# A change to a kernel

A Trainium2 kernel in raw Bass. Each change is traced through the code before it is run; then its result is given, and at the end why.

## The inputs

From the reference program:

~~~python
D_MODEL = 1024
BATCH = 1
SEQ = 512
DEPTH = 1
N_Q_HEADS = 8
N_KV_HEADS = 2
GROUP = N_Q_HEADS // N_KV_HEADS
HEAD_DIM = 64
ROT_DIM = HEAD_DIM // 4
ROPE_THETA = 500000.0
WINDOW = 128
ATTN_BLOCK = 128
ATTN_WIDTH = N_Q_HEADS * HEAD_DIM
KV_WIDTH = N_KV_HEADS * HEAD_DIM
HGRN_HEADS = 4
HGRN_KEY_DIM = 128
HGRN_VAL_DIM = 128
HGRN_KEY_WIDTH = HGRN_HEADS * HGRN_KEY_DIM
HGRN_WIDTH = HGRN_HEADS * HGRN_VAL_DIM
HGRN_CHUNK = 64
IN_SIZES = (ATTN_WIDTH, KV_WIDTH, KV_WIDTH,
            HGRN_KEY_WIDTH, HGRN_KEY_WIDTH, HGRN_WIDTH, HGRN_WIDTH,
            D_MODEL, D_MODEL)
IN_WIDTH = sum(IN_SIZES)
N_GROUPS = 4
EXPERTS_PER_GROUP = 8
N_EXPERTS = N_GROUPS * EXPERTS_PER_GROUP
TOP_K = 2
EXPERT_FF = 512
MOE_BLOCK = 128
NORM_EPS = 1e-6
CHUNK = 64
N_LEFT_CHUNKS = 8
BAND = (N_LEFT_CHUNKS + 1) * CHUNK
D_MIX = D_MODEL
D_ATTN = D_MIX // 2
N_HEADS = D_ATTN // HEAD_DIM
D_POOL = D_MIX - D_ATTN
POOL_WINDOWS = (2, 4, 8, 16)
N_POOL_GROUPS = len(POOL_WINDOWS)
def setup_inputs(seed=0):
    out = dict(first_inputs(seed))
    for name, value in second_inputs(seed + 1).items():
        if name != "x":
            out[name + "_2"] = value
    return out
def setup_inputs(seed=0):
    import zlib
    import numpy as np
    out = dict(_drawn_inputs(seed))
    spreads = {}
    factors = {'q_norm_w': 4.597,
     'k_norm_w': 7.335,
     'attn_sinks': 63.709,
     'hgrn_norm_w': 2.784,
     'b_router_group': 3.224,
     'q_norm_2': 7.971,
     'k_norm_2': 7.968}
    for name, (base, spread) in spreads.items():
        noise = np.random.default_rng([zlib.crc32(name.encode()), seed]).standard_normal(out[name].shape)
        drawn = base * np.exp(spread * noise) if base else spread * noise
        out[name] = __import__('jax').numpy.asarray(drawn.astype(out[name].dtype))
    for name, factor in factors.items():
        out[name] = (out[name] * factor).astype(out[name].dtype)
    return out
~~~

## The kernel

This version passes the check below. Parts that the changes do not touch are left out, as marked.

~~~python
from contextlib import ExitStack
import concourse.bass as bass
from concourse import mybir
ALU = mybir.AluOpType
ACT = mybir.ActivationFunctionType
AX = mybir.AxisListType
F32 = mybir.dt.float32
F32R = mybir.dt.float32r
I32 = mybir.dt.int32
U32 = mybir.dt.uint32
T, D, NB = 512, 1024, 4
EPS = 1e-6
WIN = 64
NE = 32
NP = NE // 2
GP = 4
# ... lines 17 to 30 left out
        self.sem, self.by, self.n, self.at, self.known = sem, by, 0, {}, False
# ... lines 32 to 35 left out
        self.at[key] = self.n
# ... lines 37 to 42 left out
    def wait_ge(self, sig, key):
        v = sig.value(key)
        if self.past.get(id(sig), 0) < v:
            self.past[id(sig)] = v
            self.e.wait_ge(sig.sem, v)
# ... lines 48 to 53 left out
class Banks:
    def __init__(self):
        self.held = [False] * 8
        self.at = 0
        self.lo, self.hi = 0, 8
    def span(self, lo, hi):
        self.lo, self.hi, self.at = lo, hi, lo
    def take(self, n=1):
        for _ in range(16):
            b = self.at
            if b % n == 0 and b + n <= self.hi and not any(self.held[b:b + n]):
                break
            self.at = self.at + 1 if self.at + 1 < self.hi else self.lo
        else:
            raise ValueError("no bank is free")
        self.at = b + n if b + n < self.hi else self.lo
        return self.hold(b, n)
# ... lines 71 to 75 left out
    def give(self, b, n=1):
        for i in range(n):
            self.held[b + i] = False
# ... lines 79 to 84 left out
class Feed:
# ... lines 86 to 105 left out
    def take(self, key):
        u = self.taken
        assert self.units[u].key == key, (self.units[u].key, key)
        self.split_to(u + (1 if self.spread else self.nh))
        self.taken += 1
        return self.first + u
# ... lines 112 to 142 left out
INP = [("qa", 0, 512), ("kv", 512, 768), ("qh", 768, 1280), ("gh", 2304, 2816), ("fh", 1280, 1792), ("ih", 1792, 2304),
# ... lines 144 to 184 left out
def dense(*a):
    for _ in dense_steps(*a):
        pass
def norm_order(S, feed, name, order):
    for tb in order:
# ... lines 190 to 192 left out
def schedule_mixer1(S, p1):
    feed = Feed(S, p1, 0, 2)
    banks = Banks()
# ... lines 196 to 275 left out
        todo = [(h, lv) for h in range(4) for lv in range(8)]
# ... lines 277 to 295 left out
    def branch_a():
        assert ("hg_tail2", 3) in S
        S.append(("z_load", 0))
        yield from dense_steps(S, feed, ("ba", 0), 1, 4)
    main = [dense_steps(S, feed, (n,), 2, 4) for n, _, _ in INP[2:]] + [branch_a()]
    feed.spread = True
    interleave(main, chain(attention(), hgrn()))
    feed.spread = False
    S.append(("r_load",))
    for c in range(2):
        if c:
# ... lines 307 to 315 stand in the diff
        b = banks.take()
        S.append((*step, b))
# ... lines 318 to 329 stand in the diff
        for tb in range(NB):
            for c in range(2):
                one("combine", i, tb, c)
    def slots(i):
        b1 = banks.take()
        banks.give(b1)
        b2 = banks.take()
        banks.give(b2)
        S.append(("slots", i, b1, b2))
    def down(i):
# ... lines 340 to 352 stand in the diff
            combine(i - 1)
        else:
            for q in range(GP):
                slots(q)
            S.append(("choose", 1))
        one("turn_h", i)
        if i:
            next_group(i, g, more, one, slots)
        down(i)
        if not i:
            next_group(i, g, more, one, slots)
    combine(NP - 1)
def next_group(i, g, more, one, slots):
# ... lines 366 to 377 left out
def schedule_mixer2(S, feed, p4, first4):
    banks = Banks()
# ... lines 380 to 385 left out
    main = [dense_steps(S, feed, ("in2", c), 2, 4) for c in (1, 3, 2)]
    feed.spread = True
# ... lines 388 to 458 left out
def program(nc, I, out):
# ... lines 460 to 465 left out
    def at(name, off, shape, dt=F32):
        n = 4
        for s in shape[1:]:
            n *= s
        o = arena + int(off * KB)
        assert o % 32 == 0 and o + n <= end, (name, off, n, end - arena)
        return nc.alloc_sbuf_tensor_at(name, shape, dt, offset=o)
    with ctx:
# ... lines 474 to 478 left out
        PS = ctx.enter_context(nc.psum_tensor("PS", [128, 8, 512], F32))
# ... lines 480 to 491 left out
        def cst(n):
            o, w = CW[n]
            return C1[:, o:o + w]
        def bc(a, axis, shape):
            return a.unsqueeze(axis).broadcast_to(shape)
        ident, ones = cst("ident"), cst("ones")
# ... lines 498 to 549 left out
        aTh, aTl = at("aTh", 96, [128, 4, T], F32R), at("aTl", 80, [128, 4, T], F32R)
        mTh, mTl = at("mTh", 32, [128, 8, T], F32R), at("mTl", 48, [128, 8, T], F32R)
        zr = [[at(f"zr{c}{i}", o[i // 4] + 2 * (i % 4), [128, 512]) for i in range(8)]
              for c, o in enumerate(((40, 56), (112, 120)))]
        n2b = at("n2b", 128, [128, D])
        WR = at("WR", 29, [128, 8, 36])
        BR = at("BR", 30.25, [128, 36])
        hn = at("hn", 32, [128, NB, D])
        hnT = at("hnT", 48, [128, 8, T])
        hnh, hnl = at("hnh", 64, [128, NB, D], F32R), at("hnl", 80, [128, NB, D], F32R)
        Lg = at("Lg", 104, [128, 4, 36])
        OU = at("OU", 133, [128, 256], F32R)
        RT = at("RT", 105, [128, 1600])
        M = at("M", 31, [128, 4, 32], F32R)
        WE = at("WE", 132, [128, 256])
        rkm = WE[:, 0:128].rearrange("p (b e) -> p b e", b=4)
        we = WE[:, 128:256].rearrange("p (b e) -> p b e", b=4)
        SE = at("SE", 96, [128, NB, 2 * GP, WIN], F32R)
        XG = [at(f"XG{i}", 32 + 16 * i, [128, 8, GP * 128]) for i in range(2)]
        YH, YL = at("YH", 104, [128, 2, 512], F32R), at("YL", 108, [128, 2, 512], F32R)
        ST = [at(f"ST{i}", 112 + 2 * i, [128, NB, 128], F32R) for i in range(6)]
        SG, HF, HT = (at(n, 124 + 2 * i, [128, 4, 128]) for i, n in enumerate(("SG", "HF", "HT")))
# ... lines 572 to 577 left out
        lg, le = Lg[:, :, 0:4], Lg[:, :, 4:36].rearrange("p b (g j) -> p b g j", g=4)
# ... lines 579 to 583 left out
        cnt, mxn, stp, pf = rt(32), rt(1), rt(8), rt(1)
# ... lines 585 to 608 left out
        d_first, d_const, d_late, d_out = (sig("d_" + n, 16) for n in ("first", "const", "late", "out"))
# ... lines 610 to 614 left out
        p_norm, a_norm, v_norm = sig("p_turned"), sig("a_norm"), sig("v_norm")
# ... lines 616 to 619 left out
        p_rt, a_rt, v_rt, g_rt = sig("p_route"), sig("a_route"), sig("v_route"), sig("g_route")
# ... lines 621 to 649 left out
        main, again = Moe("", False), Moe("l_", True)
# ... lines 651 to 664 left out
        for j, u in enumerate(p2):
# ... lines 666 to 673 left out
        h4 = [[(p_m2, ("wo2", 0, j // 2, j % 2))] for j in range(4)]
        place(first5, len(p5), raw, hi, lo, h4, [h4[0] + h4[2], h4[1] + h4[3]])
        for u in p1 + p3 + p4 + p5:
# ... lines 677 to 685 stand in the diff
        schedule_ffn(after, feed3, "ffn1", (0, 1, 2, 3))
        schedule_mixer2(after, feed3, p4, first4)
        schedule_ffn(after, Feed(after, p5, first5, 2), "ffn2", (3, 2, 1, 0))
        after.append(("last_load",))
        after.extend(("final", tb) for tb in range(NB))
# ... lines 691 to 696 left out
        def x_ready(port, name, tb):
            if name == "n1":
                port.wait_ge(d_x[tb], 0)
            elif name == "hn":
                port.wait_ge(v_ev, (("wo", 1), tb))
            elif name == "ffn1":
                port.wait_ge(main.v, ("x", NP - 1, tb, 1))
# ... lines 704 to 707 left out
        def normed(port, name, k):
            port.wait_ge(a_norm, (name, "h", k))
            port.wait_ge(v_norm, (name, "l", k))
# ... lines 711 to 738 left out
        def sp_program(sp):
# ... lines 740 to 750 left out
            e.dma_start(C1[:, 128:NC1], I["c_f32"][:, 128:NC1]).then_inc(*d_const(0))
            e.dma_start(M1[:, :], I["c_m1"]).then_inc(*d_const(1))
            e.dma_start(MK[:, :], I["c_mask"]).then_inc(*d_const(2))
# ... lines 754 to 768 left out
            for tb in range(NB):
                sp.wait_ge(v_norm, ("final", "x", tb))
# ... lines 771 to 782 left out
        def pool_split(pool):
            def rest(u):
# ... lines 785 to 789 left out
                pool.e.tensor_tensor(q.lo[:, c:w], q.raw[:, c:w], q.hi[:, c:w].bitcast(F32), ALU.subtract).then_inc(*g_lo(u))
            return rest
        def pool_program(pool):
# ... lines 793 to 805 left out
            def r_load():
                pool.wait_ge(v_hg, ("hTl", 3))
                e.dma_start(n2b[:, :], I["norm2_w"].partition_broadcast(128)[:, 0, :]).then_inc(*d_r(0))
                e.dma_start(WR[:, :, :], I["w_router"]).then_inc(*d_r(1))
                e.dma_start(BR[:, :], I["b_router"].partition_broadcast(128)[:, 0, :]).then_inc(*d_r(2))
# ... lines 811 to 822 left out
            def hg_tail3(h, b):
                gv = gs[:, :, h * 128:h * 128 + 128]
                pool.wait_ge(a_hg, ("gs", 3))
                e.tensor_tensor(gv, gv, bc(HNW[:, :], 1, [128, NB, 128]), ALU.mult).then_inc(*g_hg(("gs", h)))
            def hg_var(h):
                pool.wait_ge(v_hg, ("ho", h))
                pool.wait_ge(a_hg, ("sq", h))
# ... lines 830 to 842 stand in the diff
                if name in todo:
                    todo[name](*a)
            yield
            def m2_load():
                pool.wait_ge(main.p, ("d", NP - 1, 1))
# ... lines 848 to 850 left out
            def m2_bias():
                pool.wait_ge(v_norm, ("n2", "l", 7))
                e.dma_start(Bt[:, :, :], I["rel_tile"]).then_inc(*d_bt(0))
                pool.wait_ge(d_bt, 0)
                e.tensor_tensor(Bt[:, :, 128:256], Bt[:, :, 128:256], bc(cst("cmask"), 1, [128, 8, 128]),
                                ALU.add).then_inc(*g_m2("bias"))
                pool.wait_ge(v_ev, (("ffn1", "d", 1, 1), 3))
                e.memset(up[:, :, 0:16], 0.0).then_inc(*g_m2("up0"))
            def m2_norm(w):
                src = (qn, kn)[w]
                for i in (1, 3):
# ... lines 862 to 864 left out
                    e.tensor_tensor(v, v, bc(QW[:, w, :], 1, [128, 8, 64]), ALU.mult).then_inc(*g_m2(("n2", w, i)))
            def m2_pool():
# ... lines 867 to 872 left out
                for gi in range(4):
                    cur = up[:, gi, :]
                    for k in range(gi + 1):
# ... lines 876 to 881 left out
                        e.tensor_tensor(nx[:, 16:16 + T], cur[:, 16:16 + T], cur[:, 16 - d:16 - d + T],
                                        ALU.add).then_inc(*g_m2(("win", gi, k)))
# ... lines 884 to 887 left out
                    e.tensor_tensor(dd[gi][:, 0:16], cur[:, 16:32], cst("rc16")[:, gi * 16:gi * 16 + 16],
                                    ALU.mult).then_inc(*g_m2(("edge", gi)))
                    pool.wait_ge(g_m2, ("edge", gi))
                    e.tensor_tensor(dd[gi][:, :], dd[gi][:, :], up[:, gi, 16:16 + T], ALU.subtract).then_inc(*g_m2(("dd", gi)))
# ... lines 892 to 897 left out
        def pe_moe(pe, m, freed, todo):
            e = pe.e
            def taken(b):
# ... lines 901 to 913 stand in the diff
                x.then_inc(*m.p(("cols", g, c)))
                freed[b] = [(m.a, ("XG", g, c))]
            def slots_(i, b1, b2):
                q = 2 * (i % GP)
                sv = [SE[:, tb, q:q + 2, :].rearrange("p e s -> p (e s)").bitcast(F32) for tb in range(NB)]
                taken(b1)
                for tb in range(NB):
                    x = e.transpose(PS[:, b1, tb * 128:tb * 128 + 128], sv[tb], ident)
                x.then_inc(*m.p(("ST", i)))
                freed[b1] = [(m.a, ("ST", i))]
                if not m.loop:
                    pe.wait_ge(v_rt, "we")
                taken(b2)
# ... lines 927 to 929 left out
                freed[b2] = [(m.v, ("ws", i, 1))]
            def loaded(kind, i, h):
                u = first_moe + 12 * i + {"g": 0, "u": 4, "d": 8}[kind] + 2 * h
                for q in range(2):
                    pe.wait_ge(m.w[U[u + q].slot], u + q)
                return U[u].raw, U[u + 1].raw
# ... lines 936 to 942 stand in the diff
                    for q in range(2):
                        s = 128 * (i % GP) + 64 * q
                        x = e.matmul(PS[64 * q:64 * q + 64, b, :], XG[(i // GP) % 2][:, k, s:s + 64],
                                     w[q][:, kk * 512:kk * 512 + 512], start=k == 0, stop=k == 7)
                x.then_inc(*m.p((kind, i, h)))
                freed[b] = [(m.a, ("SG", i)) if kind == "g" else (m.v, ("H", i))]
            def turn_h(i, b):
                pe.wait_ge(m.v, ("H", i))
                taken(b)
                for j in range(4):
                    x = e.transpose(PS[:, b, j * 128:j * 128 + 128], HF[:, j, :], ident)
# ... lines 954 to 979 left out
        def pe_program(pe):
            e = pe.e
            freed = {}
            def taken(b):
                for s, k in freed.get(b, ()):
                    pe.wait_ge(s, k)
            def turn(name):
                xs, _, _, _, order = NORMS[name]
                for tb in order:
                    for c in range(8):
                        pe.wait_ge(d_first, 1)
                        pe.wait_ge(v_norm, (name, "x", tb))
# ... lines 992 to 1023 left out
            def ev(key, i):
# ... lines 1025 to 1097 left out
            def hg_state(h, c, bo, b):
# ... lines 1099 to 1104 left out
                if c < 3:
# ... lines 1106 to 1108 left out
                    freed[b] = [(v_hg, ("St", h, c))]
# ... lines 1110 to 1116 left out
            def hg_turn(h, b):
                pe.wait_ge(v_hg, ("hn", h))
                taken(b)
                for c in range(4):
# ... lines 1121 to 1159 stand in the diff
            pe_moe(pe, main, freed, todo)
            for name, *a in before + experts:
                if name in todo:
                    todo[name](*a)
            yield
            def m2_T(w, j, b):
                src = (qn, kn)[w]
                taken(b)
                for i in range(NB):
                    pe.wait_ge(g_m2 if i % 2 else v_m2, ("n2", w, i))
                    x = e.transpose(PS[:, b, i * 128:i * 128 + 128], src[:, i, j * 128:j * 128 + 128], ident)
# ... lines 1171 to 1240 left out
        def act_moe(act, m, todo):
            e = act.e
            def cols(g, c, b):
# ... lines 1244 to 1270 left out
        def act_program(act):
# ... lines 1272 to 1304 left out
            def ev(key, i):
# ... lines 1306 to 1381 left out
            def at_turn(it, kb, b):
# ... lines 1383 to 1385 left out
                e.copy(pTb[it % 2][:, kb, :, :].rearrange("p h q -> p (h q)"), PS[:, b, :]).then_inc(*a_at(("pT", it, kb)))
# ... lines 1387 to 1422 left out
            def hg_tail2(h):
                if h == 3:
# ... lines 1425 to 1428 left out
                    for c in range(4):
                        e.copy(aTh[:, c, :], attnT[:, c, :]).then_inc(*a_hg(("aT", c)))
            def hg_tail3(h, b):
# ... lines 1432 to 1434 left out
                e.copy(KN[:, :, :].rearrange("p c k -> p (c k)"), PS[:, b, 0:384]).then_inc(*a_hg(("KN", h)))
# ... lines 1436 to 1444 left out
                e.activation(hs, hs, ACT.Exp, scale=-0.5).then_inc(*a_hg(("he", h)))
            def hg_turn(h, b):
                act.wait_ge(p_hg, ("hT", h))
# ... lines 1448 to 1463 stand in the diff
                e.activation(e2, e2, ACT.Exp).then_inc(*a_rt("e2"))
            todo = {"norm": norm, "turn": turn, "rope": rope, "bounds": bounds, "ev": ev, "at_square": at_square, "at_qT": at_qT,
                    "at_kT": at_kT, "at_scores": at_scores, "at_turn": at_turn, "at_values": at_values, "hg_gate": hg_gate,
                    "hg_log": hg_log, "hg_scan": hg_scan, "hg_decay": hg_decay, "hg_tail1": hg_tail1, "hg_tail2": hg_tail2,
                    "hg_tail3": hg_tail3, "hg_out": hg_out, "hg_var": hg_var, "hg_turn": hg_turn, "hn": norm_hn,
                    "hn_turn": hn_turn, "hn_split": hn_split, "route": route}
            act_moe(act, main, todo)
            todo["hi"] = rounded
            for name, *a in before + experts:
                if name in todo:
                    todo[name](*((name, *a) if name == "hn" else a))
# ... lines 1475 to 1484 left out
            def m2_T(w, j, b):
                act.wait_ge(p_m2, ("T", w, j))
                e.copy((q2T, k2T)[w][:, j, :], PS[:, b, :]).then_inc(*a_m2(("T", w, j)))
# ... lines 1488 to 1495 left out
            def m2_turn(n, kb, b):
# ... lines 1497 to 1499 left out
                e.copy(P2[n % 2][kb][:, :, :].rearrange("p h q -> p (h q)"), PS[:, b, :]).then_inc(*a_m2(("P", n, kb)))
            def m2_values(n, b):
# ... lines 1502 to 1505 left out
                e.copy(a2h[:, 2 * j:2 * j + 2, q], PS[:, b, 0:256].rearrange("p (c q) -> p c q", c=2)).then_inc(*a_m2(("ah", n)))
# ... lines 1507 to 1523 left out
        def dve_moe(dve, m, todo):
            e = dve.e
            def choose(g):
                if m.loop:
# ... lines 1528 to 1539 stand in the diff
                    dve.wait_ge(m.v, ("YL", i - 8, 1))
                for q in range(2):
                    e.tensor_copy(ws[64 * q:64 * q + 64, i % 8:i % 8 + 1],
                                  PS[64 * q:64 * q + 64, b2, q:q + 1]).then_inc(*m.v(("ws", i, q)))
            def hidden(i, bg, bu):
                dve.wait_ge(m.a, ("SG", i))
                dve.wait_ge(m.p, ("u", i, 1))
                if i:
                    dve.wait_ge(m.p, ("HT", i - 1))
                e.tensor_tensor(HF[:, :, :], SG[:, :, :].rearrange("p j f -> p (j f)").rearrange("p (f j) -> p j f", j=4),
                                PS[:, bu, :].rearrange("p (f j) -> p j f", j=4), ALU.mult).then_inc(*m.v(("H", i)))
            def down(i, b):
                for h in range(2):
                    dve.wait_ge(m.a, ("YH", i, h))
                    e.scalar_tensor_tensor(out=YL[:, h, :], in0=PS[:, b + h, :], scalar=ws[:, i % 8:i % 8 + 1],
                                           in1=YH[:, h, :].bitcast(F32), op0=ALU.mult, op1=ALU.subtract).then_inc(*m.v(("YL", i, h)))
            def combine(i, tb, c, b):
                v = x_sb[:, tb, c * 512:c * 512 + 512]
                dve.wait_ge(m.p, ("back", i, tb, c))
                if i:
# ... lines 1560 to 1566 stand in the diff
                q = U[u]
                c = q.cut
                dve.wait_ge(a_hi, u)
                e.tensor_tensor(q.lo[:, 0:c], q.raw[:, 0:c], q.hi[:, 0:c].bitcast(F32), ALU.subtract).then_inc(*v_lo(u))
            def norm_dve(name, tb):
                c = slice(tb, tb + 1)
                dve.wait_ge(a_norm, (name, "sq", tb))
                e.tensor_scalar(ms4[:, c], ss4[:, c], 1.0 / D, EPS, ALU.mult, ALU.add).then_inc(*v_norm((name, "ms", tb)))
                dve.wait_ge(a_norm, (name, "sd", tb))
                e.reciprocal(rs4[:, c], sd4[:, c]).then_inc(*v_norm((name, "rs", tb)))
                dve.wait_ge(v_norm, (name, "rs", tb))
            def norm(name, tb):
                norm_dve(name, tb)
                e.tensor_scalar(NORMS[name][0][:, tb, :], x_sb[:, tb, :], rs4[:, tb:tb + 1], None,
                                ALU.mult).then_inc(*v_norm((name, "x", tb)))
            def turn(name):
                _, wcol, th, tl, _ = NORMS[name]
                for c in range(8):
                    dve.wait_ge(a_norm, (name, "h", c))
                    e.scalar_tensor_tensor(out=tl[:, c, :], in0=PS[:, c, :], scalar=wcol[:, c:c + 1], in1=th[:, c, :].bitcast(F32),
                                           op0=ALU.mult, op1=ALU.subtract).then_inc(*v_norm((name, "l", c)))
            def rope():
                dve.wait_ge(d_const, 5)
# ... lines 1590 to 1599 left out
                for q, cc in enumerate((-6.28125, -0.0019350051879882812, -3.0199159819567876e-07)):
                    dve.wait_ge(v_at, ("cw", q - 1))
                    e.scalar_tensor_tensor(out=ANG[:, :, :], in0=KF[:, :, :], scalar=cc, in1=ANG[:, :, :], op0=ALU.mult,
                                           op1=ALU.add).then_inc(*v_at(("cw", q)))
                dve.wait_ge(v_at, ("cw", 2))
                e.tensor_scalar(SN[:, :, :], ANG[:, :, :], 3.1415925, -3.1415925, ALU.min, ALU.max).then_inc(*v_at("sin"))
                e.tensor_scalar(CS[:, :, :], ANG[:, :, :], 1.5707963267948966, None, ALU.add).then_inc(*v_at("cs"))
# ... lines 1607 to 1610 left out
                e.tensor_tensor(CS[:, :, :], CS[:, :, :], KF[:, :, :], ALU.add).then_inc(*v_at("cs2"))
                dve.wait_ge(v_at, "cs2")
                e.tensor_scalar(CS[:, :, :], CS[:, :, :], 3.1415925, -3.1415925, ALU.min, ALU.max).then_inc(*v_at("cos"))
            def bounds():
                e.tensor_tensor(lm, l0, l1, ALU.max).then_inc(*v_at("lm"))
                dve.wait_ge(v_at, "lm")
                e.tensor_tensor(le0, l0, lm, ALU.subtract).then_inc(*v_at("le0"))
                e.tensor_tensor(le1, l1, lm, ALU.subtract).then_inc(*v_at("le1"))
                dve.wait_ge(a_at, "le0")
                dve.wait_ge(a_at, "le1")
                e.tensor_tensor(lsum, le0, le1, ALU.add).then_inc(*v_at("lsum"))
# ... lines 1622 to 1626 left out
                e.tensor_scalar(oml, lb, -1.0, 1.0, ALU.mult, ALU.add).then_inc(*v_at("oml"))
            def ev(key, i):
# ... lines 1629 to 1783 left out
            def hg_tail1(h):
# ... lines 1785 to 1789 left out
                e.tensor_tensor(TK[:, :].rearrange("p (n w) -> p n w", w=128), bv, bv[:, :, 127:128].broadcast_to([128, 4, 128]),
                                ALU.subtract).then_inc(*v_hg(("TK", h)))
            def hg_tail2(h):
                dve.wait_ge(a_hg, ("QB", h))
                e.tensor_tensor(QB[:, :], QB[:, :], qh[:, h, :], ALU.mult).then_inc(*v_hg(("QB", h)))
                if h == 3:
                    dve.wait_ge(p_hg, ("pr", 3, 7))
                    for c in range(4):
                        dve.wait_ge(a_hg, ("aT", c))
                        e.tensor_tensor(aTl[:, c, :], attnT[:, c, :], aTh[:, c, :].bitcast(F32),
                                        ALU.subtract).then_inc(*v_hg(("aTl", c)))
            def hg_state(h, c, bo, b):
# ... lines 1802 to 1808 left out
                else:
                    dve.wait_ge(a_hg, ("eb", h))
                    dve.wait_ge(v_hg, ("St", h, c - 1))
                    e.scalar_tensor_tensor(out=St[:, :], in0=St[:, :], scalar=eb[:, c:c + 1], in1=PS[:, b, 0:128], op0=ALU.mult,
                                           op1=ALU.add).then_inc(*v_hg(("St", h, c)))
# ... lines 1814 to 1816 left out
            def hg_var(h):
                hs = hss[:, 4 * h:4 * h + 4]
                dve.wait_ge(a_hg, ("sq", h))
                e.tensor_reduce(hs, TK[:, :].rearrange("p (c v) -> p c v", c=4), AX.X, ALU.add).then_inc(*v_hg(("hs", h)))
                dve.wait_ge(v_hg, ("hs", h))
                e.tensor_scalar(hs, hs, 1.0 / 128, EPS, ALU.mult, ALU.add).then_inc(*v_hg(("ms", h)))
            def hg_scale(h):
                dve.wait_ge(g_hg, ("hg", h))
                dve.wait_ge(a_hg, ("he", h))
                e.tensor_tensor(ho[:, h, :, :], ho[:, h, :, :], bc(hss[:, 4 * h:4 * h + 4], 2, [128, NB, 128]),
                                ALU.mult).then_inc(*v_hg(("hn", h)))
            def hg_turn(h, b):
                dve.wait_ge(a_hg, ("hTh", h))
                e.tensor_tensor(hTl[:, h, :], PS[:, b, :], hTh[:, h, :].bitcast(F32), ALU.subtract).then_inc(*v_hg(("hTl", h)))
            def norm_hn(tb):
                norm_dve("hn", tb)
# ... lines 1833 to 1846 stand in the diff
                dve.wait_ge(v_rt, (n, "max"))
                e.tensor_tensor(eq, v, bc(m, 2, full), ALU.is_equal).then_inc(*v_rt((n, "eq")))
                dve.wait_ge(v_rt, (n, "eq"))
                e.tensor_tensor(eq, eq, bc(dec, 1, full), ALU.mult).then_inc(*v_rt((n, "order")))
                dve.wait_ge(v_rt, (n, "order"))
# ... lines 1852 to 1862 stand in the diff
                dve.wait_ge(v_rt, "ls")
                e.tensor_reduce(lsel, ls.rearrange("p b g j -> p b j g"), AX.X, ALU.add).then_inc(*v_rt("lsel"))
                dve.wait_ge(v_rt, "lsel")
                first_max("1", lsel, 8, dec8, m1, o1, top1)
                dve.wait_ge(v_rt, ("1", "one"))
                e.scalar_tensor_tensor(out=l2, in0=o1, scalar=-3e38, in1=lsel, op0=ALU.mult, op1=ALU.add).then_inc(*v_rt("l2"))
                dve.wait_ge(v_rt, "l2")
                first_max("2", l2, 8, dec8, m2, o2, top2)
                dve.wait_ge(v_rt, ("2", "one"))
                for k, o in enumerate((o1, o2)):
                    e.tensor_tensor(OO[k], bc(g1h, 3, [128, 4, 4, 8]), bc(o, 2, [128, 4, 4, 8]), ALU.mult).then_inc(*v_rt(("O", k)))
# ... lines 1874 to 1885 stand in the diff
                dve.wait_ge(v_rt, "gsum")
                e.reciprocal(gsum, gsum).then_inc(*v_rt("pg"))
                e.tensor_tensor(e2, m2, m1, ALU.subtract).then_inc(*v_rt("e2"))
                dve.wait_ge(a_rt, "e2")
                e.tensor_scalar(den, e2, 1.0, None, ALU.add).then_inc(*v_rt("den"))
# ... lines 1891 to 1896 left out
                e.tensor_reduce(mxn, cnt, AX.X, ALU.max).then_inc(*v_rt("mxn"))
                dve.wait_ge(v_rt, "mxn")
                e.tensor_scalar(stp, cst("step8"), mxn, None, ALU.is_lt).then_inc(*v_rt("stp"))
                dve.wait_ge(v_rt, "stp")
                e.tensor_reduce(pf, stp, AX.X, ALU.add).then_inc(*v_rt("pf"))
                dve.wait_ge(v_rt, "pf")
                e.tensor_copy(PI[:, 0:1], pf).then_inc(*v_rt("P"))
                for k in range(2):
                    e.tensor_tensor(Of[k], Of[k], bc(gwv[:, :, k], 2, [128, 4, 32]), ALU.mult).then_inc(*v_rt(("Ow", k)))
                dve.wait_ge(v_rt, ("Ow", 1))
                e.tensor_tensor(we, Of[0], Of[1], ALU.add).then_inc(*v_rt("we"))
            todo = {"norm": norm, "turn": turn, "rope": rope, "bounds": bounds, "ev": ev, "at_square": at_square,
# ... lines 1909 to 1916 stand in the diff
                    todo[name](*a)
            yield
            def m2_norm(w):
                src, qs = (qn, kn)[w], QS2[:, 32 * w:32 * w + 32]
                for i in range(NB):
                    dve.wait_ge(a_m2, ("sq", w, i))
                    dve.wait_ge(d_b, 2)
                    e.tensor_reduce(qs[:, 8 * i:8 * i + 8], s2[0][:, i, :].rearrange("p (h d) -> p h d", h=8), AX.X,
                                    ALU.add).then_inc(*v_m2(("ss", w, i)))
                dve.wait_ge(v_m2, ("ss", w, 3))
                e.tensor_scalar(qs, qs, 1.0 / 64, EPS, ALU.mult, ALU.add).then_inc(*v_m2(("ms", w)))
# ... lines 1928 to 1930 left out
                for i in range(NB):
                    v = src[:, i, :].rearrange("p (h d) -> p h d", h=8)
                    e.tensor_tensor(v, v, bc(qs[:, 8 * i:8 * i + 8], 2, [128, 8, 64]), ALU.mult).then_inc(*v_m2(("n1", w, i)))
                    if i % 2 == 0:
                        dve.wait_ge(v_m2, ("n1", w, i))
                        e.tensor_tensor(v, v, bc(QW[:, w, :], 1, [128, 8, 64]), ALU.mult).then_inc(*v_m2(("n2", w, i)))
            def m2_scores(n):
# ... lines 1938 to 1947 left out
                e.scalar_tensor_tensor(out=s[:, :, Wf:W], in0=PS[:, 4:8, Wf:W], scalar=0.125, in1=Bt[:, 4 * j:4 * j + 4, 256 - Wn:256],
                                       op0=ALU.mult, op1=ALU.add).then_inc(*v_m2(("s", n)))
                done = "s"
                if Wf:
                    done = "far"
                    e.scalar_tensor_tensor(out=s[:, :, 0:Wf], in0=PS[:, 4:8, 0:Wf], scalar=0.125,
                                           in1=bc(bfar[:, 4 * j:4 * j + 4], 2, [128, 4, Wf]), op0=ALU.mult,
                                           op1=ALU.add).then_inc(*v_m2(("far", n)))
# ... lines 1956 to 1969 left out
            def m2_values(n, b):
# ... lines 1971 to 1973 left out
                e.tensor_tensor(a2l[:, 2 * j:2 * j + 2, q], PS[:, b, 0:256].rearrange("p (c q) -> p c q", c=2),
                                a2h[:, 2 * j:2 * j + 2, q].bitcast(F32), ALU.subtract).then_inc(*v_m2(("al", n)))
            def m2_pooled(gi, b):
                dve.wait_ge(a_m2, ("pTh", gi))
                e.scalar_tensor_tensor(out=pTl[:, gi, :], in0=PS[:, b, :], scalar=psc[:, gi:gi + 1], in1=pTh[:, gi, :].bitcast(F32),
                                       op0=ALU.mult, op1=ALU.subtract).then_inc(*v_m2(("pTl", gi)))
            def wo2(tb, c, half):
                if half:
                    v = x_sb[:, tb, c * 512:c * 512 + 512]
                    dve.wait_ge(p_m2, ("wo2", tb, c, 1))
                    e.tensor_tensor(v, v, PS[:, c, :], ALU.add).then_inc(*v_m2(("x", tb, c)))
# ... lines 1985 to 2080 left out
def kernel(**inputs):
# ... lines 2082 to 2088 left out
    def cols(n):
# ... lines 2090 to 2107 left out
    I = {n: nc.dram_tensor("in_" + n, a.shape, mybir.dt.from_np(a.dtype), kind="ExternalInput").ap()
         for n, a in arrays.items()}
# ... lines 2110 to 2113 left out
~~~

## The check

Each version is built for the chip and then run in the instruction-level simulator with its race detector on. The run must end, and the outputs must be finite and agree with the reference within bounds. A version can fail by a data race, a semaphore race, a deadlock, NaN or inf, wrong values, a read of memory that it has not written, or a refusal by the build. The simulator fills memory that was never written with NaN and refuses most reads of bytes that still belong to an earlier tile.

## Change 1, to the kernel above

~~~diff
--- before.py
+++ after.py
@@ -307,9 +307,18 @@
             S.append(("z_load", c))
             dense(S, feed, ("ba", c), 1, 4)
         dense(S, feed, ("bh", c), 1, 4)
-    for c in range(2):
-        dense(S, feed, ("wo", c), 2, 4)
+    S.append(("ones",))
+    dense(S, feed, ("wo", 0), 2, 4)
+    last = len(S)
+    dense(S, feed, ("wo", 1), 2, 4)
     assert feed.taken == len(p1)
+    for n, step in enumerate(S[last:]):
+        if step[0] == "ev":
+            i = step[2]
+            at = S.index(step, last) + 1
+            S[at:at] = [("hn", i)] + [("hn_turn", i - 2)] * (i >= 2)
+    S.extend((("logits", 0), ("hn_turn", 2), ("hn_split", 0), ("logits", 1), ("hn_split", 1), ("logits", 2), ("hn_turn", 3),
+              ("hn_split", 2), ("logits", 3), ("hn_split", 3), ("route",)))
 def schedule_moe(S, loop):
     banks = Banks()
     def one(*step):
@@ -318,12 +327,18 @@
         banks.give(b)
     if loop:
         S.append(("choose", 0))
-    else:
-        one("route")
     def product(kind, i):
         b = banks.take()
         for h in range(2):
             S.append(("gu", kind, i, h, b))
+        banks.give(b)
+        return b
+    def first_gate():
+        b = banks.take()
+        for h in range(2):
+            for c in range(5 - 2 * h):
+                one("cols", 0, 5 * h + c)
+            S.append(("gu", "g", 0, h, b))
         banks.give(b)
         return b
     def combine(i):
@@ -340,13 +355,11 @@
         b = banks.take(2)
         S.append(("down", i, b))
         banks.give(b, 2)
-    for c in range(8):
-        one("cols", 0, c)
     for i in range(NP):
         g, more = i // GP, i // GP + 1 < NP // GP
         if i and i % GP == 0 and more:
             S.append(("choose", g + 1))
-        b1 = product("g", i)
+        b1 = product("g", i) if i else first_gate()
         b2 = product("u", i)
         S.append(("hidden", i, b1, b2))
         if i:
@@ -677,9 +690,6 @@
             u.slot = moe_raw.index(u.raw)
         before, experts, experts_again, after = [], [], [], []
         schedule_mixer1(before, p1)
-        norm_before_moe = [("hn", tb) for tb in range(NB)]
-        before.extend(norm_before_moe)
-        before.extend((("hn_turn",), ("logits",), ("hn_split",)))
         schedule_moe(experts, False)
         schedule_moe(experts_again, True)
         feed3 = Feed(after, p3, first3, 2)
@@ -830,13 +840,11 @@
                 pool.wait_ge(g_hg, ("gs", h))
                 e.tensor_tensor(ho[:, h, :, :], ho[:, h, :, :], gs[:, :, h * 128:h * 128 + 128],
                                 ALU.mult).then_inc(*g_hg(("hg", h)))
-            def hn_split():
-                for tb in range(NB):
-                    pool.wait_ge(a_rt, ("hnh", tb))
-                    e.tensor_tensor(hnl[:, tb, :].rearrange("t (k p) -> t k p", k=8),
-                                    hn[:, tb, :].rearrange("t (p k) -> t k p", k=8),
-                                    hnh[:, tb, :].bitcast(F32).rearrange("t (k p) -> t k p", k=8),
-                                    ALU.subtract).then_inc(*g_rt(("hnl", tb)))
+            def hn_split(tb):
+                pool.wait_ge(a_rt, ("hnh", tb))
+                e.tensor_tensor(hnl[:, tb, :].rearrange("t (k p) -> t k p", k=8), hn[:, tb, :].rearrange("t (p k) -> t k p", k=8),
+                                hnh[:, tb, :].bitcast(F32).rearrange("t (k p) -> t k p", k=8),
+                                ALU.subtract).then_inc(*g_rt(("hnl", tb)))
             todo = {"z_load": z_load, "r_load": r_load, "hg_scaled": hg_scaled, "hg_tail2": hg_tail2, "hg_tail3": hg_tail3,
                     "hg_var": hg_var, "hn_split": hn_split, "lo": rest}
             for name, *a in before + experts:
@@ -901,13 +909,12 @@
                 for s, k in freed.get(b, ()):
                     pe.wait_ge(s, k)
             def cols(g, c, b):
-                pe.wait_ge(m.v, ("S", g))
-                if not m.loop:
-                    pe.wait_ge(a_rt, ("hnh", 3))
-                    pe.wait_ge(g_rt, ("hnl", 3))
                 taken(b)
                 f = slice(c * 128, c * 128 + 128)
                 for tb in range(NB):
+                    pe.wait_ge(m.v, ("S", g, tb))
+                    if not m.loop:
+                        pe.wait_ge(g_rt, ("hnl", tb))
                     sv = SE[:, tb, :, :].rearrange("p e s -> p (e s)")
                     e.matmul(PS[:, b, :], hnh[:, tb, f], sv, start=tb == 0, stop=False)
                     x = e.matmul(PS[:, b, :], hnl[:, tb, f], sv, start=False, stop=tb == 3)
@@ -936,7 +943,7 @@
             def gu(kind, i, h, b):
                 if h == 0:
                     taken(b)
-                    pe.wait_ge(m.a, ("XG", i // GP, 7))
+                pe.wait_ge(m.a, ("XG", i // GP, 4 * h + 3))
                 w = loaded(kind, i, h)
                 for kk in range(4):
                     k = 4 * h + kk
@@ -1121,39 +1128,41 @@
                     x = e.transpose(PS[:, b, c * 128:c * 128 + 128], ho[:, h, c, :], ident)
                 x.then_inc(*p_hg(("hT", h)))
                 freed[b] = [(v_hg, ("hTl", h))]
-            def hn_turn():
-                for tb in range(NB):
-                    for c in range(8):
-                        pe.wait_ge(v_norm, ("hn", "x", tb))
-                        if tb == 0:
-                            taken(c)
-                        x = e.transpose(PS[:, c, tb * 128:tb * 128 + 128], hn[:, tb, c * 128:c * 128 + 128], ident)
-                        if tb == 3:
-                            x.then_inc(*p_rt(("hnT", c)))
-                            freed[c] = [(v_rt if c % 2 else a_rt, ("hnT", c))]
-            def logits():
+            def hn_turn(tb):
+                pe.wait_ge(v_norm, ("hn", "x", tb))
+                for g in range(2):
+                    b = 4 + 2 * (tb % 2) + g
+                    taken(b)
+                    for c in range(4):
+                        x = e.transpose(PS[:, b, c * 128:c * 128 + 128], hn[:, tb, (4 * g + c) * 128:(4 * g + c) * 128 + 128], ident)
+                    x.then_inc(*p_rt(("hnT", tb, g)))
+                    freed[b] = [(v_rt if g else a_rt, ("hnT", tb, g))]
+            def logits(tb):
                 pe.wait_ge(d_r, 2)
+                pe.wait_ge(a_rt, ("hnT", tb, 0))
+                pe.wait_ge(v_rt, ("hnT", tb, 1))
+                if tb == 0:
+                    taken(0)
                 for k in range(8):
-                    pe.wait_ge(v_rt if k % 2 else a_rt, ("hnT", k))
-                    for tb in range(NB):
-                        if k == 0:
-                            taken(tb)
-                        x = e.matmul(PS[:, tb, 0:36], hnT[:, k, tb * 128:tb * 128 + 128], WR[:, k, :], start=k == 0, stop=k == 7)
-                        if k == 7:
-                            x.then_inc(*p_rt(("lg", tb)))
-                            freed[tb] = [(v_rt, ("lg", tb))]
-            def route(b):
-                taken(b)
+                    x = e.matmul(PS[:, 0, tb * 36:tb * 36 + 36], hnT[:, k, tb * 128:tb * 128 + 128], WR[:, k, :], start=k == 0,
+                                 stop=k == 7)
+                x.then_inc(*p_rt(("lg", tb)))
+                freed[0] = [(v_rt, "lg")]
+            def route():
                 pe.wait_ge(v_rt, ("ou", 1))
                 pe.wait_ge(v_rt, "M")
-                for tb in range(NB):
-                    for q in range(tb + 1):
-                        x = e.matmul(PS[:, b, tb * 32:tb * 32 + 32], OU[:, 0:128] if q < tb else OU[:, 128:256], M[:, q, :],
-                                     start=q == 0, stop=q == tb)
+                taken(1)
+                e.matmul(PS[:, 1, 0:128], OU[:, 128:256], M[:, :, :].rearrange("p b e -> p (b e)"), start=True, stop=False)
+                for q in range(3):
+                    x = e.matmul(PS[:, 1, 32 * q + 32:128].rearrange("p (b e) -> p b e", e=32), OU[:, 0:128],
+                                 bc(M[:, q, :], 1, [128, 3 - q, 32]), start=False, stop=q == 2)
+                x.then_inc(*p_rt("rank"))
+                taken(2)
                 for q in range(NB):
-                    x = e.matmul(PS[:, b, 128:160], OU[:, 0:128], M[:, q, :], start=q == 0, stop=q == 3)
+                    x = e.matmul(PS[:, 2, 0:32], OU[:, 0:128], M[:, q, :], start=q == 0, stop=q == 3)
                 x.then_inc(*p_rt("count"))
-                freed[b] = [(v_rt, "count")]
+                freed[1] = [(v_rt, "rkm")]
+                freed[2] = [(v_rt, "count")]
             todo = {"turn": turn, "mm": mm, "ev": ev, "at_qT": at_qT, "at_kT": at_kT, "at_scores": at_scores, "at_turn": at_turn,
                     "at_values": at_values, "hg_products": hg_products, "hg_tail3": hg_tail3, "hg_state": hg_state,
                     "hg_turn": hg_turn, "hn_turn": hn_turn, "logits": logits, "route": route}
@@ -1448,16 +1457,15 @@
                 e.copy(hTh[:, h, :], PS[:, b, :]).then_inc(*a_hg(("hTh", h)))
             def norm_hn(name, tb):
                 norm_act("hn", tb, hn)
-            def hn_turn():
-                for c in range(0, 8, 2):
-                    act.wait_ge(p_rt, ("hnT", c))
-                    e.copy(hnT[:, c, :], PS[:, c, :]).then_inc(*a_rt(("hnT", c)))
-            def hn_split():
-                for tb in range(NB):
-                    act.wait_ge(v_norm, ("hn", "x", tb))
-                    e.copy(hnh[:, tb, :].rearrange("t (k p) -> t k p", k=8),
-                           hn[:, tb, :].rearrange("t (p k) -> t k p", k=8)).then_inc(*a_rt(("hnh", tb)))
-            def route(b):
+            def hn_turn(tb):
+                act.wait_ge(p_rt, ("hnT", tb, 0))
+                e.copy(hnT[:, 0:4, tb * 128:tb * 128 + 128], PS[:, 4 + 2 * (tb % 2), :].rearrange("p (c t) -> p c t", c=4)).then_inc(
+                    *a_rt(("hnT", tb, 0)))
+            def hn_split(tb):
+                act.wait_ge(v_norm, ("hn", "x", tb))
+                e.copy(hnh[:, tb, :].rearrange("t (k p) -> t k p", k=8),
+                       hn[:, tb, :].rearrange("t (p k) -> t k p", k=8)).then_inc(*a_rt(("hnh", tb)))
+            def route():
                 act.wait_ge(v_rt, "dlg")
                 e.activation(dlg, dlg, ACT.Exp).then_inc(*a_rt("dlg"))
                 act.wait_ge(v_rt, "e2")
@@ -1528,12 +1536,12 @@
                     dve.wait_ge(m.v, "rk")
                 if g:
                     dve.wait_ge(m.p, ("ws", GP * g - 1))
-                pick(g)
-            def pick(g):
+                for tb in range(NB):
+                    pick_block(g, tb)
+            def pick_block(g, tb):
                 n = 2 * GP
-                e.tensor_tensor(SE[:, :, :, :], bc(rkm[:, :, n * g:n * g + n], 3, [128, NB, n, WIN]),
-                                cst("iota").unsqueeze(1).unsqueeze(1).broadcast_to([128, NB, n, WIN]),
-                                ALU.is_equal).then_inc(*m.v(("S", g)))
+                e.tensor_tensor(SE[:, tb, :, :], bc(rkm[:, tb, n * g:n * g + n], 2, [128, n, WIN]),
+                                bc(cst("iota"), 1, [128, n, WIN]), ALU.is_equal).then_inc(*m.v(("S", g, tb)))
             def slots_(i, b1, b2):
                 dve.wait_ge(m.p, ("ws", i))
                 if i >= 8:
@@ -1560,7 +1568,7 @@
                     dve.wait_ge(m.v, ("x", i - 1, tb, c))
                 e.tensor_tensor(v, v, PS[:, b, :], ALU.add).then_inc(*m.v(("x", i, tb, c)))
             todo.update({"choose": choose, "slots": slots_, "hidden": hidden, "down": down, "combine": combine})
-            return pick
+            return pick_block
         def dve_program(dve):
             e = dve.e
             def rest(u):
@@ -1833,14 +1841,20 @@
                 dve.wait_ge(d_r, 2)
                 e.scalar_tensor_tensor(out=hn[:, tb, :], in0=x_sb[:, tb, :], scalar=rs4[:, tb:tb + 1], in1=n2b[:, :], op0=ALU.mult,
                                        op1=ALU.mult).then_inc(*v_norm(("hn", "x", tb)))
-            def hn_turn():
-                for c in range(1, 8, 2):
-                    dve.wait_ge(p_rt, ("hnT", c))
-                    e.tensor_copy(hnT[:, c, :], PS[:, c, :]).then_inc(*v_rt(("hnT", c)))
-            def logits():
-                for tb in range(NB):
-                    dve.wait_ge(p_rt, ("lg", tb))
-                    e.tensor_tensor(Lg[:, tb, :], PS[:, tb, 0:36], BR[:, :], ALU.add).then_inc(*v_rt(("lg", tb)))
+            def hn_turn(tb):
+                dve.wait_ge(p_rt, ("hnT", tb, 1))
+                e.tensor_copy(hnT[:, 4:8, tb * 128:tb * 128 + 128],
+                              PS[:, 5 + 2 * (tb % 2), :].rearrange("p (c t) -> p c t", c=4)).then_inc(*v_rt(("hnT", tb, 1)))
+            def logits(tb):
+                if tb < 3:
+                    return
+                dve.wait_ge(p_rt, ("lg", 3))
+                e.tensor_tensor(Lg[:, :, :], PS[:, 0, 0:144].rearrange("p (b j) -> p b j", b=4), bc(BR[:, :], 1, [128, 4, 36]),
+                                ALU.add).then_inc(*v_rt("lg"))
+            def make_ones():
+                dve.wait_ge(d_const, 5)
+                e.tensor_copy(OU[:, 0:128], ones).then_inc(*v_rt(("ou", 0)))
+                e.tensor_copy(OU[:, 128:256], cst("ustrict")).then_inc(*v_rt(("ou", 1)))
             def first_max(n, v, size, dec, m, eq, s):
                 full = [128, 4, size]
                 e.tensor_reduce(m, v, AX.X, ALU.max).then_inc(*v_rt((n, "max")))
@@ -1852,11 +1866,9 @@
                 e.tensor_reduce(s, eq, AX.X, ALU.max).then_inc(*v_rt((n, "top")))
                 dve.wait_ge(v_rt, (n, "top"))
                 e.tensor_tensor(eq, eq, bc(s, 2, full), ALU.is_equal).then_inc(*v_rt((n, "one")))
-            def route(b):
+            def route():
                 dec8 = cst("dec8")
-                e.tensor_copy(OU[:, 0:128], ones).then_inc(*v_rt(("ou", 0)))
-                e.tensor_copy(OU[:, 128:256], cst("ustrict")).then_inc(*v_rt(("ou", 1)))
-                dve.wait_ge(v_rt, ("lg", 3))
+                dve.wait_ge(v_rt, "lg")
                 first_max("g", lg, 4, dec8[:, 4:8], gm, g1h, gtop)
                 dve.wait_ge(v_rt, ("g", "one"))
                 e.tensor_tensor(ls, le, bc(g1h, 3, [128, 4, 4, 8]), ALU.mult).then_inc(*v_rt("ls"))
@@ -1874,12 +1886,14 @@
                 dve.wait_ge(v_rt, ("O", 1))
                 e.tensor_tensor(M[:, :, :], Of[0], Of[1], ALU.add).then_inc(*v_rt("M"))
                 dve.wait_ge(v_rt, "M")
-                dve.wait_ge(p_rt, "count")
-                e.scalar_tensor_tensor(out=rkm, in0=PS[:, b, 0:128].rearrange("p (b e) -> p b e", b=4), scalar=1.0,
+                dve.wait_ge(p_rt, "rank")
+                e.scalar_tensor_tensor(out=rkm, in0=PS[:, 1, 0:128].rearrange("p (b e) -> p b e", b=4), scalar=1.0,
                                        in1=M[:, :, :].bitcast(F32), op0=ALU.add, op1=ALU.mult).then_inc(*v_rt("rkm"))
                 dve.wait_ge(v_rt, "rkm")
-                pick(0)
-                e.tensor_copy(cnt, PS[:, b, 128:160]).then_inc(*v_rt("count"))
+                for tb in range(NB):
+                    pick_block(0, tb)
+                dve.wait_ge(p_rt, "count")
+                e.tensor_copy(cnt, PS[:, 2, 0:32]).then_inc(*v_rt("count"))
                 e.tensor_tensor(dlg, lg, bc(gm, 2, [128, 4, 4]), ALU.subtract).then_inc(*v_rt("dlg"))
                 dve.wait_ge(a_rt, "dlg")
                 e.tensor_reduce(gsum, dlg, AX.X, ALU.add).then_inc(*v_rt("gsum"))
@@ -1909,8 +1923,9 @@
                     "at_norm": at_norm, "at_rope": at_rope, "at_scores": at_scores, "at_weights": at_weights, "hg_zero": hg_zero,
                     "hg_gate": hg_gate, "hg_scan": hg_scan, "hg_decay": hg_decay, "hg_scaled": hg_scaled, "hg_place": hg_place,
                     "hg_tail1": hg_tail1, "hg_tail2": hg_tail2, "hg_state": hg_state, "hg_out": hg_out, "hg_var": hg_var,
-                    "hg_scale": hg_scale, "hg_turn": hg_turn, "hn": norm_hn, "hn_turn": hn_turn, "logits": logits, "route": route}
-            pick = dve_moe(dve, main, todo)
+                    "hg_scale": hg_scale, "hg_turn": hg_turn, "hn": norm_hn, "hn_turn": hn_turn, "logits": logits, "route": route,
+                    "ones": make_ones}
+            pick_block = dve_moe(dve, main, todo)
             todo["lo"] = rest
             for name, *a in before + experts:
                 if name in todo:
~~~

### Trace

1. Hunks in the diff's order.
- `schedule_mixer1`: new step `("ones",)` before the `wo` products. `("hn", i)` and `("hn_turn", i - 2)` are inserted after each `ev` of `("wo", 1)`, and a tail of `logits`, `hn_turn`, `hn_split`, `route` follows.
- `schedule_moe`: `one("route")` and the loop over 8 `cols` go. `first_gate` issues 5 `cols`, gate half 0, 3 `cols`, gate half 1.
- `program`: the old `hn` steps leave `before`.
- Pool: `hn_split(tb)` works per block, key `("hnl", tb)`.
- PE: `cols` waits on `("S", g, tb)` and `("hnl", tb)`. `gu` waits on `("XG", g, 4h+3)`. `hn_turn(tb)` uses banks 4 to 7, `logits(tb)` bank 0 columns 0:144, `route` banks 1 and 2, keys `rank` and `count`.
- ACT: `hn_turn(tb)`, `hn_split(tb)`, and `route()` without a bank.
- DVE: `pick_block` writes one block of `SE`; new `hn_turn`, `logits`, `make_ones`; `route` reads banks 1 and 2.

2. Inserted order. `ev(key, i)` has two arguments, so `step[2]` is the block. After ev 0 comes hn 0; after ev 1, hn 1; after ev 2, hn 2 and turn 0; after ev 3, hn 3 and turn 1. The tail is logits 0, turn 2, split 0, logits 1, split 1, logits 2, turn 3, split 2, logits 3, split 3, route. Each turn t precedes logits t: 0, 1 and 2 are turned before logits 2, and 3 before logits 3. `S.index(step, last)` finds the same step, because the insertions have other names.

3. Are the writes of `hn` too early? `hn` is at 32 to 48 KB, exactly over `mTh`, the operand of the `wo` products. `hn[:, 2, :]` covers 40 to 44 KB, chunks 4 and 5 of `mTh`. DVE now writes it after ev 2, where formerly all four evs preceded it on DVE. The loop order of `mm` inside a weight unit is left out, so whether block 3 still reads those chunks cannot be read. The DVE write waits `a_norm ("hn","sq",tb)`, and ACT's `norm_act("hn", tb, hn)` is handed the same buffer. Its start is gated by `v_ev (("wo", 1), tb)` in `x_ready`, which the diff leaves alone. ACT's earliest access to `hn` for block tb is therefore gated as before as far as the printed lines show; the body of `norm_act` is left out. No new conflict is established, but this stays the weakest place.

4. `hnT` at 48 to 64 KB covers `mTl`. ACT and DVE write it only after `p_rt ("hnT", tb, g)`. The Trainium skill states that MATMULs start and complete in program order, so this key follows every product before turn 0 on the PE queue. Whether a product of block 3 stands after ev 2 depends on the omitted `dense_steps`. Nothing printed puts one there.

5. Transpose banks. Block 0 uses 4 and 5, block 1 uses 6 and 7, block 2 again 4 and 5, block 3 again 6 and 7. ACT reads `4 + 2 * (tb % 2)` into `hnT[:, 0:4]`; DVE reads `5 + 2 * (tb % 2)` into `hnT[:, 4:8]`. Turn 2 calls `taken(4)`, which waits `(a_rt, ("hnT", 0, 0))`; bank 5 waits the `v_rt` twin. Reader and key agree with `a_rt if g == 0`. No two engines share a bank unsynchronised.

6. Do four logit groups in bank 0 destroy one another? Each starts with `start=k == 0`, clearing bits over the bank but no data. Group tb finishes k = 7 before group tb+1 starts, and the columns are disjoint (0:36, 36:72, 72:108, 108:144). The skill's PSUM page allows groups that are not open together. DVE reads only after `("lg", 3)`, so no collision occurs. `taken(0)` at tb 0 waits the last reader from `wo`.

7. Rank arithmetic. The first product writes all 128 columns with `ustrict` times each block. q = 0 adds the sums of block 0 to columns 32:128, q = 1 those of block 1 to 64:128, q = 2 those of block 2 to 96:128. Block 3 receives blocks 0, 1, 2 and its own strict part, the old formula. The shapes are [3,32], [2,32], [1,32] on both sides. Bits are set by the first product, so all later ones add. A moving operand with step 0 only reads and stays inside `M`. The counts are small integers. Bank 2 holds the total over four blocks, as before.

8. Route hand-off. PE waits `("ou", 1)` and `M`. DVE waits `rank`, writes `rkm`, then picks four blocks, then waits `count` and reads bank 2. PE issues `count` without waiting for DVE beyond `M`, in another bank, so there is no cycle. `freed[1]` is `rkm` and `freed[2]` is `count`, the actual last reads.

9. `make_ones` writes `OU`, 133 to 134 KB, earlier than before. `n2b` ends at 132 and `WE` at 133, `zr` at 128. The new write follows the `bh` step on DVE. Mixer buffers of omitted lines could lie there, but none is printed. `d_const` 5 covers the constants.

10. `SE` per block. `bc(rkm[:, tb, n*g:n*g+n], 2, [128, n, WIN])` against iota gives the old values one block at a time. DVE waits `rkm` first, and for g > 0 it waits `ws` of expert pair 4g-1 before overwriting. `cols` waits each block's key before its matmul.

11. The removed `("hnh", 3)` wait. Pool's `hn_split` waits `a_rt ("hnh", tb)` before it increments `("hnl", tb)`, and `cols` waits `("hnl", tb)` before both matmuls. The ordering is transitive.

12. `XG0` lies over `hn`. ACT evacuates a `cols` bank only after its tb 3 matmul, which required `hnl` 0 to 3, hence all reads by Pool and ACT. The PE transposes are earlier on PE. This closes the overwrite. `XG1` lies over `hnT`, last read in logits 3, also earlier on PE.

13. `first_gate`. Bank 0 is held. `cols` 0 to 4 take banks 1 to 5, gate half 0 uses bank 0 after `(v_rt, "lg")`, and `cols` 5, 6 take 6, 7. `cols` 7 skips held bank 0 and takes 1, freed by `("XG", 0, 0)`. Half 0 reads k = 0..3 and waits `XG` 3; half 1 reads 4..7 and waits `XG` 7. The accumulation in bank 0 is untouched by products in other banks. Both halves precede `up`, so `hidden` gets full sums.

14. Deadlock. ACT order is turn 2, split 0, split 1, turn 3, split 2, split 3, route. PE logits 0 needs turn 0 on ACT and DVE, both before anything that waits on logits. DVE's turn 3 precedes its single logits wait. Every wait points backwards in the schedule. Each handler signature matches its step, `route()` included.

15. Weighing. The riskiest new access is the early DVE write of `hn` over `mTh`, and its DVE gate `a_norm ("hn","sq",tb)` sits behind an ACT access whose gate is unchanged. The early `OU` write rests on an unseen layout. The bank, rank, `SE` and `XG` changes all close on printed waits. The forecast is a pass, with the doubt on those two memory reuses.

Verdict before the run: it passes the check (chance of passing: 77 in 100).

### Result

The version failed with a data race.

~~~text
RaceCondition: Single-core race (core 0)
WRITE(hn_151) without proper synchronization with prior op READ(mTh_130) which is PE instruction #1710, but this WRITE is only synchronized with PE instructions through #1700.
Prior Instruction I-7976 :  PE Matmult out=[dt.float32@PS_set+1536:[[4096, 128], [1, 512]]] in=[dt.float32r@lo1_56_set:[[2048, 128], [1, 512]], dt.float32r@mTh_130_set+2432:[[4096, 128], [1, 128]]] start_tensor_calc=False stop_tensor_calc=False tile_size=(128, 128) tile_position=(0, 0) 
Current Instruction I-1814 : ACT Activation wait:S[v_evicted]>=43 out=[dt.float32@hn_151_set+2048:[[4096, 128], [1, 1024]], dt.float32@SM_69_set+94:[[176, 128], [1, 1]]] in=[dt.float32@x_sb_67_set+2048:[[4096, 128], [1, 1024]], 0, 1, 0] func=ActivationFunctionType.Square  update:S[a_norm]++1
~~~

## Trying a fix

ACT's Square writes `hn_151` at +2048, so block 2, after `v_evicted` >= 43. PE #1710 reads `mTh_130` at +2432 = 4*512 + 384: chunk 4, token block 3, into bank 3. `hn` and `mTh` both start at 32 KB, so `hn` block 2 covers `mTh` chunks 4 and 5. `x_ready` waits only for ev 2, which covers PE through #1700. The change set this off by placing `("hn", 2)` before ev 3. A repair must hold this write until ev 3. Changing the wait alone would deadlock: ACT would wait for ev 3 while DVE's earlier `hn` 2 waits for ACT's `("hn", "sq", 2)`. So `hn` 2 moves behind ev 3 as well. Blocks 0 and 1 cover chunks 0 to 3, likely finished by the preceding weight unit; block 3 already follows ev 3.

~~~diff
--- before.py
+++ after.py
@@ -317,5 +317,5 @@
             i = step[2]
             at = S.index(step, last) + 1
-            S[at:at] = [("hn", i)] + [("hn_turn", i - 2)] * (i >= 2)
+            S[at:at] = [("hn", tb) for tb in ((0,), (1,), (), (2, 3))[i]] + [("hn_turn", i - 2)] * (i >= 2)
     S.extend((("logits", 0), ("hn_turn", 2), ("hn_split", 0), ("logits", 1), ("hn_split", 1), ("logits", 2), ("hn_turn", 3),
               ("hn_split", 2), ("logits", 3), ("hn_split", 3), ("route",)))
@@ -709,5 +709,5 @@
                 port.wait_ge(d_x[tb], 0)
             elif name == "hn":
-                port.wait_ge(v_ev, (("wo", 1), tb))
+                port.wait_ge(v_ev, (("wo", 1), tb if tb < 2 else 3))
             elif name == "ffn1":
                 port.wait_ge(main.v, ("x", NP - 1, tb, 1))
~~~

Ev 3 likely waits for the last product of block 3, so ACT's write follows #1710, and DVE's write follows ACT's. DVE reaches ev 3 before `hn` 2, so no cycle arises. Turn 0 may still run before ev 3, but it writes `hnT` columns 0:128, which overlie only block 0's columns of `mTl`. The early `OU` write and the left-out product order could hide a second fault; a pass is nevertheless likely. Chance of passing: 84 in 100.

The patched version passed the check.

The run confirms that the new place and gate of `hn` 2 close the race, without a deadlock; the patched version was not run on a chip. The patch cures the fault and gives up only the overlap of `hn` 2 with block 3's work. "A repair must hold this write until ev 3" is too strong: separating the buffers would also do. That chunks 0 to 3 were finished, and that ev 3 waits for the last product of block 3, were guesses at left-out lines; the passing run agrees with both.

## Why change 1 failed

The Trainium skill's overview says that engines run in parallel and sync only by semaphores. A write into reused bytes therefore needs waits, direct or through a chain, that cover every remaining reader on another engine, whichever block that reader works on. Before the change all four `hn` steps stood after ev 3; which wait of that order protected the bytes is not printed. A chip would be exposed too: block 3 could multiply overwritten data.

The trace in hindsight. Step 3 went wrong. It found the overlap, 40 to 44 KB on chunks 4 and 5, and asked whether block 3 still reads them. It then closed on "ACT's earliest access to `hn` for block tb is therefore gated as before". The wait's text is indeed unchanged, but step 2 had just placed `hn` 2 between ev 2 and ev 3. By the message the eviction of block 2 covers PE only through #1700, while block 3 reads chunk 4 at #1710.

Step 15 repeats the error by resting the DVE write on that ACT access, which is itself the racing one.

Step 4 closes the reuse of `mTl` by `hnT` on "Nothing printed puts one there", an absence and no ordering. The printed shapes give the better reason. Both are `[128, 8, T]` at 48 KB, so turn tb writes the bytes of token block tb alone, and it waits `("hn", "x", tb)`, which follows that block's eviction. The patched version keeps this overlap and passes.

To carry over. When a step moves earlier over a reused buffer, list every remaining reader of those bytes and find the wait or order that covers each; an unchanged wait on one block's eviction does not cover a later product of another block that reads the same operand chunks.
